# A change to a kernel

A Trainium2 kernel in raw Bass. Each change is traced through the code before it is run; then its result is given, and at the end why.

## The inputs

From the reference program:

~~~python
D_MODEL = 1024
BATCH = 1
SEQ = 1024
DEPTH = 2
DEC_BATCH = 8
DEC_SEQ = 4
PAST_LEN = 4096
PAGE_SIZE = 128
N_MIXERS = 2
N_ATTN_LAYERS = (DEPTH + 1) // 2
N_MLSTM_LAYERS = DEPTH // 2
N_META = 16
EPS = 1e-6
ATT_HEADS = 16
ATT_KV_HEADS = 4
ATT_GROUP = ATT_HEADS // ATT_KV_HEADS
ATT_HEAD_DIM = D_MODEL // ATT_HEADS
WINDOW = 128
ATT_BLOCK = 128
NUM_BUCKETS = 32
MAX_DISTANCE = 128
ML_HEADS = 4
ML_DK = (D_MODEL // 2) // ML_HEADS
ML_DV = D_MODEL // ML_HEADS
ML_CHUNK = 64
GATE_SOFTCAP = 15.0
D_FF = 4 * D_MODEL
kernel_name = "hybrid_swa_sink_mlstm_decoder_step"
~~~

The reference program's inputs, by name, type and shape:

~~~text
x_prompt: float32 [1, 1024, 1024]
x_sample: float32 [8, 4, 1024]
cache_k: float32 [1, 8, 128, 4, 64]
cache_v: float32 [1, 8, 128, 4, 64]
state_C: float32 [1, 8, 4, 128, 256]
state_n: float32 [1, 8, 4, 128]
state_m: float32 [1, 8, 4]
meta_tokens: float32 [16, 1024]
rel_table: float32 [32, 16]
norm_mix: float32 [2, 1024]
norm_mlp: float32 [2, 1024]
attn_w_qkv: float32 [1, 1024, 1536]
attn_q_norm: float32 [1, 64]
attn_k_norm: float32 [1, 64]
attn_sinks: float32 [1, 16]
attn_w_o: float32 [1, 1024, 1024]
mlstm_w_in: float32 [1, 1024, 3072]
mlstm_w_gate: float32 [1, 1024, 8]
mlstm_b_gate: float32 [1, 8]
mlstm_out_norm: float32 [1, 1024]
mlstm_w_out: float32 [1, 1024, 1024]
mlp_w_up: float32 [2, 1024, 4096]
mlp_w_down: float32 [2, 4096, 1024]
~~~

## The kernel

This version passes the check below. Parts that the changes do not touch are left out, as marked.

~~~python
from contextlib import ExitStack
import numpy as np
import concourse.bass as bass
from concourse import mybir
F32 = mybir.dt.float32
F32R = mybir.dt.float32r
ACT = mybir.ActivationFunctionType
ALU = mybir.AluOpType
AX = mybir.AxisListType.X
P = 128
D = 1024
KC = D // P
SEQ, META, NB, NS = 1024, 16, 8, 4
SAMPLE = NB * NS
BLK = 128
NBLK = SEQ // BLK
COL_S = SEQ
COL_M = SEQ + SAMPLE
# ... lines 19 to 22 left out
TILES = NBLK + 1
# ... lines 24 to 122 left out
def build(nc, a, out, scratch):
    with ExitStack() as ctx:
# ... lines 125 to 190 left out
        ps = ctx.enter_context(nc.psum_tensor("ps", [P, 8, 512], F32))
# ... lines 192 to 198 left out
        def sem(name):
            return ctx.enter_context(nc.semaphore(name))
# ... lines 201 to 223 left out
        def raw_target(r):
            return sum(raw_per[r % 2:r + 1:2])
# ... lines 226 to 231 left out
        def split_hi(act, slot, rslot, j, down, raw_wait, outs_wait):
# ... lines 233 to 236 left out
            nc.scalar.activation(unit_view(w_hi, slot, down), raw_unit(j, rslot, down),
                                 ACT.Copy).then_inc(w_hi_ready, 1)
# ... lines 239 to 257 left out
        def chunk_mms(slot, k, kc, cols, bank, hi, lo, k_of, start, stop, w=TG):
# ... lines 259 to 306 left out
        def norm_hi_act(act, m, f, x, h_hi):
            t = norm_cols(m)
            nc.scalar.activation(h_hi[:, f, t], x[:, f, t], ACT.Copy,
# ... lines 310 to 344 left out
        def acc_hi_act(act, m):
            t = norm_cols(m)
            act.wait_ge(norm_acc, acc_base(m + 1))
            nc.scalar.activation(ones_r[:, :], ones, ACT.Copy)
            nc.scalar.activation(acc_hi[:, t], acc[:, t], ACT.Copy).then_inc(acc_hi_ready, 1)
# ... lines 350 to 359 left out
        def norm_pe(pe, m, g):
# ... lines 361 to 366 left out
            elif g == 2 and m != 2:
# ... lines 368 to 437 left out
        def take_x(eng, c, half):
            n = x_rows(c)
            eng.wait_ge(xt_ready, 2 * c + half + 1)
            src = ps[:, turn_banks[c][half], :].rearrange("p (f n) -> p f n", f=4)[:, :, 0:n]
            return x[:, 4 * half:4 * half + 4, c * P:c * P + n], src
        def take_x_act(act, c):
            o, i = take_x(act, c, 0)
            nc.scalar.activation(o, i, ACT.Copy).then_inc(x_by_act, 1)
# ... lines 446 to 458 left out
        def diag_pool(pool):
            for c in range(TILES):
# ... lines 461 to 467 left out
                elif c == 0:
# ... lines 469 to 473 left out
        def first_hi_act(act, g):
            c = slice(g * TG, g * TG + TG)
            for f in range(KC):
                if f % 4 == 0:
                    act.wait_ge((x_by_act, x_by_dve)[f // 4], GROUP_TILES[g])
                nc.scalar.activation(h_hi[:, f, c], x[:, f, c], ACT.Copy, scale=gains[:, gain_of[0], f:f + 1]
# ... lines 480 to 487 left out
        def first_group_pe(pe, u, g, sides=None, between=None):
# ... lines 489 to 508 left out
            elif u == 0:
# ... lines 510 to 547 left out
        def first_sides_pe(pe, k):
            if k == 3:
                qkv_side_pe(pe, 0, 0)
            elif k == 6:
                pe.wait_ge(line_c, 1)
                qkv_side_pe(pe, 0, 1)
            elif k == KC + 1:
                qkv_side_pe(pe, 0, 2)
            elif k in (KC + 3, KC + 5, KC + 7):
# ... lines 557 to 660 left out
        def qkv_side_pe(pe, u, g):
# ... lines 662 to 665 left out
            elif s == 0:
# ... lines 667 to 673 left out
            else:
                pe.wait_ge(out_free, u + 1)
                src = vT
                for t in range(4 * g, min(4 * g + 4, TILES)):
                    n = x_rows(t)
                    last = nc.tensor.transpose(ps[0:n, side_bank(s), (t % 4) * P:(t % 4) * P + P],
                                               src[:, t * P:t * P + n], ident)
# ... lines 681 to 701 left out
        def qkv_act(act):
            for u in range(1, 12):
# ... lines 704 to 706 left out
                elif u == V_LAST:
                    att_first_act(act)
                if u == V_UNITS:
                    act.wait_ge(const_in, 16 * len(small))
                    nc.scalar.activation(head_ones_r[:, :], head_ones, ACT.Copy)
# ... lines 712 to 759 left out
        def turns_pe(pe, n):
# ... lines 761 to 764 left out
                    nr = x_rows(t)
                    nc.tensor.transpose(ps[0:nr, bank, 2 * BLK + P * i:2 * BLK + P * i + P], vT[:, t * P:t * P + nr],
                                        ident)
            elif CACHE_TURNS <= n < CACHE_TURNS + 2:
                t, nr = cache_src[n - CACHE_TURNS]
                for gp in range(2):
                    nc.tensor.transpose(ps[0:nr, bank, 2 * BLK + P * gp:2 * BLK + P * gp + P],
                                        kn[:, gp, t * P:t * P + nr], ident)
        def turns_dve(dve, n):
            src = ps[:, 6 + n % 2, 2 * BLK:4 * BLK]
            if V_TURNS <= n < CACHE_TURNS:
                t0 = 2 * (n - V_TURNS)
                nr, tiles = (P, 2) if t0 + 2 <= NBLK else (LAST, 1)
                nc.vector.tensor_copy(v_tok[0:nr, t0:t0 + tiles, P:2 * P],
                                      src[0:nr, :].rearrange("p (t n) -> p t n", t=2)[:, 0:tiles, :]
                                      ).then_inc(v_taken, 1)
            elif CACHE_TURNS <= n < CACHE_TURNS + 2:
                j = n - CACHE_TURNS
                nr = cache_src[j][1]
                nc.vector.tensor_copy(tokout[j][0:nr, :], src[0:nr, :]).then_inc(cache_c, 1)
        def last_meta_dve(dve):
            dve.wait_ge(v_taken, V_TAKEN)
            nc.vector.tensor_copy(v_meta[:, P:2 * P], v_tok[SAMPLE:LAST, NBLK, P:2 * P]).then_inc(vmeta_done, 1)
        def caches_v(sp):
            for i in range(2):
                src = a["cache_k" if i == 0 else "cache_v"][0]
                sp.dma_start(out[4 + i][0][:, 0:WIN - NS, :, :], src[:, NS:WIN, :, :]).then_inc(kv_out, 16)
            sp.wait_ge(v_taken, V_TAKEN)
            sp.dma_start(out[3][0, 0].rearrange("s h d -> s (h d)"), v_tok[:, NBLK - 1, :]).then_inc(kv_out, 16)
            for b in range(NB):
                sp.dma_start(out[5][0, b, WIN - NS:WIN].rearrange("s h d -> s (h d)"),
                               v_tok[NS * b:NS * b + NS, NBLK, :]).then_inc(kv_out, 16)
        def caches_k(sp):
            sp.wait_ge(cache_c, 2)
            sp.dma_start(out[2][0, 0].rearrange("s h d -> s (h d)"), tokout[0][:, :]).then_inc(kv_out, 16)
            for b in range(NB):
                sp.dma_start(out[4][0, b, WIN - NS:WIN].rearrange("s h d -> s (h d)"),
                               tokout[1][NS * b:NS * b + NS, :]).then_inc(kv_out, 16)
        rel_ext = at("rel_ext", R3 + NBLK * D * 4, [BUCKETS + 1, QH])
        bucket = at("bucket", R3 + NBLK * D * 4 + 64, [BUCKETS + 1, LINE])
        line = at("line", R0 + 35232, [QH, LINE])
        s_bias = at("s_bias", R1, [P, WIN + NS])
        line_in, line_mm, line_c = sem("line_in"), sem("line_mm"), sem("line_c")
        bias_in = sem("bias_in")
        rel_one = sem("rel_one")
        k0_in, first_done, first_free = sem("k0_in"), sem("first_done"), sem("first_free")
        def bias_pool(pool):
            pool.dma_start(bucket[:, :], a["buckets"]).then_inc(line_in, 16)
            pool.dma_start(rel_ext[0:BUCKETS, :], a["rel_table"]).then_inc(line_in, 16)
        def head_of(step, k):
            return 8 * (step // 2) + 4 * (k // 2) + 2 * (step % 2) + k % 2
        def line_src(base, dims):
            return bass.AP(scratch["line"].tensor, base, dims)
        def line_write(sp):
            sp.wait_ge(line_c, 1)
            sp.dma_start(scratch["line"][:, 0:COPIES, :], line[:, :].unsqueeze(1).to_broadcast([QH, COPIES, LINE])
                         ).then_inc(line_out, 16)
        def bias_read(sp):
            sp.wait_ge(line_out, 16)
            sp.wait_ge(x_saved, 32)
            sp.wait_ge(norm_lo, 3 * KC)
            for p0 in range(0, P, COPIES):
                sp.dma_start(bias[p0:p0 + COPIES, :, :],
                             line_src(BLK - 1 - p0, [[LINE - 1, COPIES], [BLK * LINE, QH], [1, 2 * BLK]])
                             ).then_inc(bias_in, 16)
        NG = 4 * TILES
        P_BUFS = 4
        LAG, READY = 4, 2
        SPREAD_AT, BUILD_AT = NG // 2, NG // 2 + 4
        prob = [at(f"prob{i}", (R4, R4 + 4096, R5, R1 + 29216)[i], [P, 4, 2 * BLK]) for i in range(P_BUFS)]
        probT = at("probT", WHI + 4096 * (10 % 4), [P, 2, 4, 2, BLK])
        probT_3 = at("probT_3", WLO + 4096 * (11 % 4), [P, 4, 2, BLK])
        prob_m = at("prob_m", R0 + 36768, [META, 4, META])
        prob_1 = at("prob_1", WLO + 4096 * (10 % 4), [P, 4, 2 * BLK])
        at_s = at_c + 352 + 2048
        stat = at("stat", at_s, [P, P_BUFS, 5, 4])
        esink = at("esink", at_s + 320, [P, P_BUFS, 4])
        o_hi = at("o_hi", R3, [P, KC, TP], F32R)
        o_lo = at("o_lo", R2, [P, KC, TP], F32R)
        s_done, s_taken = sem("s_done"), sem("s_taken")
# ... lines 845 to 850 stand in the diff
        def prob_of(n, rows, k, cols):
            if n == 0:
                return prob_m[rows, k, cols.start - BLK:cols.stop - BLK]
            return (prob_1 if n == 1 else prob[p_buf(n)])[rows, k, cols]
        def probT_of(n):
            return probT_3[:, :, :, :] if n % 3 == 2 else probT[:, n % 3, :, :, :]
        def block_of(n):
            step, b = divmod(n, TILES)
            if b == 0:
                return (COL_M, META), (0, None, 0), BLK, BLK + META, step
            col = BLK * (b - 1)
# ... lines 862 to 867 stand in the diff
            if n >= 2:
                pe.wait_ge(s_taken, n - 1)
            for i in range(2):
                for par in range(2):
                    rows = slice(HD * par, HD * par + HD)
                    bank = 2 * (n % 2) + par
                    lhsT = q[rows, 4 * gp + 2 * ip + i, qc:qc + nq]
                    o = ps[0:nq, bank, 2 * BLK * i:2 * BLK * i + 2 * BLK]
                    if npk == BLK:
                        last = nc.tensor.matmul(o, lhsT, kn[rows, gp, pc:pc + 2 * BLK], start=True, stop=True)
                    else:
                        if npk:
                            nc.tensor.matmul(o[:, k0:BLK], lhsT, kn[rows, gp, pc:pc + npk],
                                             start=True, stop=True)
                        last = nc.tensor.matmul(o[:, BLK:k1], lhsT, kn[rows, gp, qc:qc + nq],
                                                start=True, stop=True)
            last.then_inc(s_done, 1)
        def att_transpose_pe(pe, n):
            (qc, nq), (pc, _, npk), k0, k1, step = block_of(n)
# ... lines 887 to 892 stand in the diff
                    if nk:
                        o = ps[0:nk, bank, (k % 2) * 2 * BLK + part * BLK:][:, 0:nq]
                        last = nc.tensor.transpose(o, prob_of(n, slice(0, nq), k, slice(c0, c0 + nk)),
                                                   ident[0:nq, 0:nq])
            last.then_inc(t_done, 1)
        def att_values_pe(pe, n):
            (qc, nq), (pc, pt, npk), k0, k1, step = block_of(n)
            b = n % TILES
            gp, ip = divmod(step, 2)
            if n >= 2:
                pe.wait_ge(o_taken, n - 1)
            turns_pe(pe, n)
            if n == 0:
                pe.wait_ge(vmeta_done, 1)
            if n == 2 * TILES:
# ... lines 908 to 913 stand in the diff
                    o = ps[HD * par:HD * par + HD, 6 + n % 2, 0:2 * BLK].rearrange("p (i s) -> p i s", i=2)[:, :, 0:nq]
                    v = v_tok[:, t, cols] if t is not None else v_meta[:, cols]
                    if nk:
                        last = nc.tensor.matmul(o, v, probT_of(n)[0:nk, 2 * par:2 * par + 2, part, 0:nq],
                                                start=part == 0 or npk == 0, stop=part == 1)
            last.then_inc(pv_done, 1)
        def att_first_pe(pe, i):
            if i == 0:
                pe.wait_ge(out_free, V_LAST)
                att_scores_pe(pe, 0)
            elif i == 1:
                qkv_side_pe(pe, V_LAST - 1, 0)
            elif i == 2:
                att_scores_pe(pe, 1)
                qkv_side_pe(pe, V_LAST - 1, 1)
            else:
                qkv_side_pe(pe, V_LAST - 1, 2)
        def att_pe(pe):
            for n in range(2, NG + 6, 2):
                if 6 <= n < NG + LAG:
                    att_transpose_pe(pe, n - 4)
                if n == NG:
                    turn_k_pe(pe, 0)
                    turn_k_pe(pe, 1)
                if n == NG + 2:
                    sample_scores_pe(pe)
                if n < NG:
                    if n == 3 * TILES - 1:
                        pe.wait_ge(qk_normed, 30)
                    att_scores_pe(pe, n)
                    att_scores_pe(pe, n + 1)
                if n == 2:
                    pe.wait_ge(qk_ln, 30)
                    pe.wait_ge(out_free, V_LAST + 1)
                    att_transpose_pe(pe, 0)
                    att_transpose_pe(pe, 1)
                if 6 <= n < NG + LAG:
                    att_transpose_pe(pe, n - 3)
                if n >= 6:
                    att_values_pe(pe, n - 5)
                if 4 <= n < NG + LAG:
                    att_values_pe(pe, n - 4)
                if n == NG:
                    turn_k_pe(pe, 2)
                    turn_k_pe(pe, 3)
        def att_softmax_dve(dve, n):
            (qc, nq), (pc, _, npk), k0, k1, step = block_of(n)
            b3 = p_buf(n)
            st = stat[0:nq, b3, :, :]
            dve.wait_ge(s_done, n + 1)
            if n >= P_BUFS:
                dve.wait_ge(t_done, n - P_BUFS + 1)
            if n == 3:
                dve.wait_ge(out_free, V_LAST + 1)
            if n == P_BUFS:
                dve.wait_ge(qk_sum, 30)
            src = ps[0:nq, 2 * (n % 2):2 * (n % 2) + 2, :].rearrange("p b (i s) -> p (b i) s", i=2)
            pr = prob_of(n, slice(0, nq), slice(0, 4), slice(k0, k1))
            for k in range(4):
                last = nc.vector.tensor_tensor_reduce(
                    out=pr[:, k, :], in0=src[:, k, k0:k1], in1=bias[0:nq, head_of(step, k), k0:k1], scale=-1.0,
                    scalar=nsinks[0:nq, 4 * step + k:4 * step + k + 1], op0=ALU.add, op1=ALU.min,
                    accum_out=st[:, 1, k:k + 1])
            last.then_inc(s_taken, 1)
        def att_logit_pool(pool, n):
            (qc, nq), (pc, _, npk), k0, k1, step = block_of(n)
            st = stat[0:nq, p_buf(n), :, :]
            pool.wait_ge(s_taken, n + 1)
            nc.gpsimd.tensor_tensor(st[:, 2, :], sinks[0:nq, 4 * step:4 * step + 4], st[:, 1, :], ALU.add
                                    ).then_inc(logit_done, 1)
        def att_exp_act(act, n):
            (qc, nq), (pc, _, npk), k0, k1, step = block_of(n)
            b3 = p_buf(n)
            st = stat[0:nq, b3, :, :]
            act.wait_ge(s_taken, n + 1)
            for k in range(4):
                pr = prob_of(n, slice(0, nq), k, slice(k0, k1))
                nc.scalar.activation(pr, pr, ACT.Exp, scale=-1.0, bias=st[:, 1, k:k + 1],
                                     accum_out=st[:, 3, k:k + 1])
            act.wait_ge(logit_done, n + 1)
            nc.scalar.activation(esink[0:nq, b3, :], st[:, 2, :], ACT.Exp).then_inc(exp_done, 1)
        def att_den_pool(pool, n):
            nq = block_of(n)[0][1]
            b3 = p_buf(n)
            st = stat[0:nq, b3, :, :]
            pool.wait_ge(exp_done, n + 1)
            nc.gpsimd.tensor_tensor(st[:, 3, :], st[:, 3, :], esink[0:nq, b3, :], ALU.add).then_inc(den_done, 1)
        def att_den_dve(dve, n):
            nq = block_of(n)[0][1]
            st = stat[0:nq, p_buf(n), :, :]
            dve.wait_ge(den_done, n + 1)
            nc.vector.reciprocal(st[:, 4, :], st[:, 3, :]).then_inc(rden_done, 1)
        def att_scale_pool(pool, n):
            (qc, nq), (pc, _, npk), k0, k1, step = block_of(n)
            b3 = p_buf(n)
            pool.wait_ge(rden_done, n + 1)
            pr = prob_of(n, slice(0, nq), slice(0, 4), slice(k0, k1))
            nc.gpsimd.tensor_tensor(pr, pr, stat[0:nq, b3, 4, :].unsqueeze(2).to_broadcast([nq, 4, k1 - k0]),
                                    ALU.mult).then_inc(prob_ready, 1)
        def att_pT_act(act, n):
            (qc, nq), (pc, _, npk), k0, k1, step = block_of(n)
            act.wait_ge(t_done, n + 1)
            if n >= 3:
# ... lines 1017 to 1028 stand in the diff
            c = 4 * gp + 2 * ip
            src = ps[:, 6 + n % 2, 0:2 * BLK].rearrange("p (i s) -> p i s", i=2)[:, :, 0:nq]
            return src, o_hi[:, c:c + 2, qc:qc + nq], o_lo[:, c:c + 2, qc:qc + nq]
        def att_o_dve(dve, n):
            src, hi, lo = o_views(n)
            dve.wait_ge(pv_done, n + 1)
            nc.vector.tensor_copy(hi, src).then_inc(o_hi_done, 1)
            turns_dve(dve, n)
            dve.wait_ge(o_hi_done, n + 1)
            nc.vector.tensor_tensor(lo, src, hi.bitcast(F32), ALU.subtract).then_inc(o_taken, 1)
        def att_first_act(act):
            qkv_side_act(act, V_LAST - 1, (0,))
            att_exp_act(act, 0)
            qkv_side_act(act, V_LAST - 1, (1,))
            att_exp_act(act, 1)
            qkv_side_act(act, V_LAST - 1, (2,))
        def att_act(act):
            for n in range(READY + 1, NG + LAG):
                if n in (3, 4):
                    att_pT_act(act, n - 3)
                if n >= LAG + 2:
                    att_pT_act(act, n - LAG)
                if n <= NG:
                    att_exp_act(act, n - 1)
                if n == NG + 1:
                    turn_k_act(act, 3)
        def att_first_dve(dve):
            dve.wait_ge(bias_in, 16 * 8)
            att_softmax_dve(dve, 0)
            qkv_side_dve(dve, V_LAST - 1, (0,))
            att_softmax_dve(dve, 1)
            att_den_dve(dve, 0)
            qkv_side_dve(dve, V_LAST - 1, (1,))
            split_lo_static(dve, V_LAST + AHEAD)
            att_den_dve(dve, 1)
            qkv_side_dve(dve, V_LAST - 1, (2,))
        def att_dve(dve):
            for n in range(2, NG + 6, 2):
                if n == SPREAD_AT:
# ... lines 1068 to 1073 stand in the diff
                    turn_k_dve(dve, 0)
                    turn_k_dve(dve, 1)
                if READY < n <= NG:
# ... lines 1077 to 1082 stand in the diff
                    turn_k_dve(dve, 2)
                if n < NG:
                    att_den_dve(dve, n)
                if n == CACHE_TURNS + LAG + 1:
                    last_meta_dve(dve)
            sample_softmax_dve(dve)
            sample_scale_dve(dve)
        SK = WIN + SAMPLE
        k_raw = at("k_raw", R1 + 544, [P, NB, KH * HD])
        kcT = at("kcT", R1 + 544 + 8192, [P, 2, NB, WIN])
        v_c = at("v_c", R1 + 544 + 16384, [P, NB, KH * HD])
        q_big = at("q_big", R1 + 544 + 24576, [P, 2, NB, 2 * P // NS])
        pnT = at("pnT", R1 + 544 + 24576, [SAMPLE, 4, P])
        used_bias = R0 + 8608 + 9216
        sb_new = at("sb_new", used_bias, [P, 4, SK])
        s_prob = at("s_prob", used_bias + 2560, [P, 4, SK])
        pcT = at("pcT", used_bias + 5120, [P, 4, P])
        s_stat = at("s_stat", used_bias + 7168, [P, 6, 4])
        s_sink = at("s_sink", at_s + 320 + 64 + 64, [P, 2])
        small += [(s_sink[64 * half:64 * half + 64, 0:1],
                   bass.AP(a["attn_sinks"].tensor, 0, [[1, QH], [0, NS], [1, 1]])) for half in range(2)]
        kc_in, q_spread, sb_built = sem("kc_in"), sem("q_spread"), sem("sb_built")
        s_turns, k_copied = sem("sample_pe"), sem("k_copied")
        ss_dve, ss_exp = sem("sample_softmax"), sem("ss_exp")
        sp_copied = sem("sp_copied")
        so_hi, so_lo = sem("so_hi"), sem("so_lo")
        def sample_loads(sp):
            sp.wait_ge(out_ready, 12)
            sp.dma_start(k_raw[:, :, :], a["cache_k"][0].rearrange("b s h d -> s b (h d)")).then_inc(kc_in, 16)
            sp.dma_start(v_c[:, :, :], a["cache_v"][0].rearrange("b s h d -> s b (h d)")).then_inc(kc_in, 16)
            sp.wait_ge(line_out, 16)
            for half in range(2):
                sp.dma_start(s_bias[64 * half:64 * half + 64, :],
                               line_src(BLK - 1, [[BLK * LINE, QH], [LINE - 1, NS], [1, WIN + NS]])
                               ).then_inc(kc_in, 16)
        def spread_dve(dve):
            dve.wait_ge(out_ready, 12)
            nc.vector.memset(o_hi[:, :, T:TP].bitcast(F32), 0.0)
            nc.vector.memset(o_lo[:, :, T:TP].bitcast(F32), 0.0)
            nc.vector.memset(q_big[:, :, :, :], 0.0).then_inc(q_spread, 1)
            dve.wait_ge(q_spread, 1)
            for gp in range(2):
                for par in range(2):
                    g = 2 * gp + par
                    rows = slice(HD * par, HD * par + HD)
                    dst = q_big[rows, gp, :, 16 * g:16 * g + 16].rearrange("p b (c i) -> p b c i", i=NS)
                    src = q[rows, 4 * gp:4 * gp + 4, COL_S:COL_M].rearrange("p c (b i) -> p b c i", i=NS)
                    nc.vector.tensor_copy(dst, src).then_inc(q_spread, 1)
        def turn_k_pe(pe, j):
            if j == 0:
                pe.wait_ge(kc_in, 64)
                pe.wait_ge(s_taken, NG - 1)
            elif j == 2:
                pe.wait_ge(k_copied, 2)
            for i in range(4):
                b = 4 * (j % 2) + i
                last = nc.tensor.transpose(ps[:, j % 2, P * i:P * i + P],
                                           k_raw[:, b, P * (j // 2):P * (j // 2) + P], ident)
            last.then_inc(s_turns, 1)
        def turn_k_dve(dve, j):
            dve.wait_ge(s_turns, j + 1)
            nc.vector.tensor_copy(kcT[:, j // 2, 4 * (j % 2):4 * (j % 2) + 4, :],
                                  ps[:, j % 2, :].rearrange("p (b s) -> p b s", b=4)).then_inc(k_copied, 1)
        def turn_k_act(act, j):
            act.wait_ge(s_turns, j + 1)
            nc.scalar.activation(kcT[:, j // 2, 4 * (j % 2):4 * (j % 2) + 4, :],
                                 ps[:, j % 2, :].rearrange("p (b s) -> p b s", b=4), ACT.Copy).then_inc(k_copied, 1)
        def sample_bias_pool(pool):
            pool.wait_ge(kc_in, 64)
            pool.wait_ge(s_taken, 2 * TILES)
            nc.gpsimd.memset(sb_new[:, :, WIN:SK], NEG).then_inc(sb_built, 1)
            nc.gpsimd.tensor_copy(sb_new[:, :, 0:WIN], s_bias[:, 0:WIN].unsqueeze(1).to_broadcast([P, 4, WIN])
                                  ).then_inc(sb_built, 1)
            for b in range(NB):
                pool.wait_ge(sb_built, 2 + b)
                rows = slice(64 * (b % 2), 64 * (b % 2) + 64)
                nc.gpsimd.tensor_copy(sb_new[rows, b // 2, WIN + NS * b:WIN + NS * b + NS],
                                      s_bias[rows, WIN:WIN + NS]).then_inc(sb_built, 1)
            pool.wait_ge(sb_built, 2 + NB)
        def sample_scores_pe(pe):
            pe.wait_ge(s_taken, NG)
# ... lines 1164 to 1212 left out
        def sample_copy_act(act):
            act.wait_ge(s_turns, 6)
            nc.scalar.activation(pcT[:, :, :], ps[:, 7, :].rearrange("p (t r) -> p t r", t=4), ACT.Copy
# ... lines 1216 to 1228 left out
        def sample_o(gp, par):
            rows = slice(HD * par, HD * par + HD)
            src = ps[rows, 6, 256 * gp:256 * gp + 256].rearrange("p (b h c i) -> p b h c i", b=NB, h=2, i=NS)
            hi, lo = (o[rows, 4 * gp:4 * gp + 4, COL_S:COL_M].rearrange("p c (b i) -> p b c i", i=NS)
                      for o in (o_hi, o_lo))
            return src[:, :, par], hi, lo
        def sample_o_act(act):
            act.wait_ge(s_turns, 7)
            for k in range(4):
                src, hi, lo = sample_o(k % 2, k // 2)
                nc.scalar.activation(hi, src, ACT.Copy).then_inc(so_hi, 1)
        def sample_o_dve(dve):
            for k in range(4):
                src, hi, lo = sample_o(k % 2, k // 2)
                dve.wait_ge(so_hi, 2 * (k // 2) + 2)
                nc.vector.tensor_tensor(lo, src, hi.bitcast(F32), ALU.subtract).then_inc(so_lo, 1)
# ... lines 1245 to 1250 left out
        def reload_x(sp):
            sp.wait_ge(s_taken, NG)
# ... lines 1253 to 1267 left out
        def wo_pe(pe):
            pe.wait_ge(w_lo_ready, U_WO + 1)
            pe.wait_ge(o_taken, NG - TILES + 4)
            group_pe(pe, U_WO, N_WO, 0, o_hi, o_lo, TG)
            pe.wait_ge(o_taken, NG - TILES + 7)
            group_pe(pe, U_WO, N_WO, 1, o_hi, o_lo, TG)
            pe.wait_ge(o_taken, NG)
# ... lines 1275 to 1300 left out
        up_ready, prod, up_taken, added, fac_lo, ring_lo_ready = s_done, t_done, s_taken, o_taken, logit_done, rden_done
        act_sqd, fac_hi, ring_hi_ready, t_made, w_sum = exp_done, pT_ready, qk_rstd, prob_ready, sb_built
        ring_in = [kc_in, bias_in]
        SHARED = {"ring_hi_ready": 3 * (V_LAST - V_UNITS), "w_sum": 2 + NB, "ring_in0": 64, "ring_in1": 16 * 8}
        def since(name, layer, count):
            return count + (SHARED.get(name, NG) + layer * PER_LAYER[name])
# ... lines 1307 to 1396 left out
        def ring_unit_hi(act, layer, i, j, in_count, done):
            act.wait_ge(ring_in[RAW_OF[j]], since(f"ring_in{RAW_OF[j]}", layer, in_count))
            for k, hi, lo in unit_parts(j):
                last = nc.scalar.activation(hi, raw_unit8(j)[:, k, :], ACT.Copy)
# ... lines 1401 to 1411 left out
        def prod_hi(act, layer, i, m):
# ... lines 1413 to 1416 left out
            elif name == "P1":
# ... lines 1418 to 1420 left out
            elif m < 7:
                act.wait_ge(up_ready, since("up_ready", layer, i * 4 + 4))
            elif m < RING:
# ... lines 1424 to 1426 left out
            nc.scalar.activation(ring_prod(m)[0], raw_block(p, kh, fh), ACT.Copy).then_inc(ring_hi_ready, 1)
# ... lines 1428 to 1434 left out
        def weight_sum_pool(pool, layer, i, p, n):
# ... lines 1436 to 1441 left out
            elif n == 1:
                pool.wait_ge(ring_lo_ready, since("ring_lo_ready", layer, split_of("P7")))
                nc.gpsimd.tensor_tensor(a21, a22, a21, ALU.subtract).then_inc(w_sum, 1)
            elif n == 2:
# ... lines 1446 to 1458 left out
        def factor_hi(act, layer, i, idx, f, entry):
            if f in T_OF:
                act.wait_ge(t_made, since("t_made", layer, i * 8 + (4 * idx + T_OF[f] + 1)))
            elif f == 0:
# ... lines 1463 to 1467 left out
            nc.scalar.activation(f_hi[:, f, idx, 0:half_cols(layer)], factor_src(layer, f), ACT.Copy
# ... lines 1469 to 1474 left out
        def t_pool(pool, layer, i, idx, n):
# ... lines 1476 to 1481 left out
            elif n == 1:
# ... lines 1483 to 1485 left out
            elif n == 2:
# ... lines 1487 to 1569 left out
        def mlp_act(act, layer, u0, n0, prefetch, norm=None):
# ... lines 1571 to 1581 left out
            for j in range(4):
                if j == 0:
                    act.wait_ge(prod, since("prod", layer, i * NPROD))
                    act.wait_ge(act_sqd, since("act_sqd", layer, 4 * i + 1))
                    nc.scalar.activation(act_hi[:, 0, t], act_sq[0][:, t], ACT.Copy).then_inc(up_done, 1)
# ... lines 1587 to 1639 left out
        def mlp_dve(dve, layer, u0, n0, x, prefetch, norm=None, takes=None, units=8):
# ... lines 1641 to 1648 left out
            for j in range(4):
# ... lines 1650 to 1663 left out
                elif j > 1:
# ... lines 1665 to 1722 left out
        def product_pe(pe, layer, i, m):
# ... lines 1724 to 1734 left out
            elif name == "P2" and p == 0:
# ... lines 1736 to 1899 left out
        SK_STEP, SK_OUT, SK_HI, SK_LO = NG, 16, 1, 8
# ... lines 1901 to 2022 left out
        def bc_load(pool, c):
            if c == 1:
                pool.wait_ge(out_ready, N_OUT - 1)
            elif c == 2:
                pool.wait_ge(og_out, 16 * (KC - 1))
            elif c == 4:
# ... lines 2029 to 2138 left out
        def in_dve(dve):
            for c in range(24):
# ... lines 2141 to 2159 left out
                elif c < 8:
                    times_rstd(grp(qk[:, c, :]), n, DK ** -0.5)
                elif c < 16:
# ... lines 2163 to 2191 left out
        def hview(bank, n, rows=P):
# ... lines 2193 to 2213 left out
        def first_keys_pe(pe, g):
            if g == 0:
                keys_pe(pe, 0)
            elif g == 1:
# ... lines 2218 to 2421 left out
        def y_tok_act(act, c):
            act.wait_ge(r_ready, c)
            for h in range(MH):
                last = nc.scalar.activation(y_tok[:, h, :], ps[:, h, 0:DV], ACT.Copy, scale=yst[:, 4, h:h + 1])
            last.then_inc(ytok_ready, 1)
        def y_hi_act(act, c):
            act.wait_ge(y_ready, c)
            nc.scalar.activation(y_hi[:, :, BLK * (c - 1):BLK * c], y_g[:, :, :], ACT.Copy).then_inc(yhi_ready, 1)
# ... lines 2430 to 2474 left out
        def s_out_act(act):
# ... lines 2476 to 2483 left out
            nc.scalar.activation(y_s[:, :], ps[:, 7, 0:DV], ACT.Copy, scale=sc[:, 6:7]).then_inc(s_y, 1)
# ... lines 2485 to 2506 left out
        def s_hi_act(act):
            act.wait_ge(s_gated, 1)
            nc.scalar.activation(y_hi[:, :, SC], y_gs[:, :, :], ACT.Copy).then_inc(s_hi, 1)
# ... lines 2510 to 2521 left out
        def stack_k_act(act):
            act.wait_ge(sk_in, 16 * len(small) + 16 * 8)
            nc.scalar.activation(k_hl[:, :, :], k_f[:, :, :], ACT.Copy).then_inc(sk_hi, 1)
        def stack_v_act(act):
            act.wait_ge(cup_ready, 4 * TILES)
            nc.scalar.activation(v_hl[:, :, 0:VH], v_f[:, :, :], ACT.Copy).then_inc(sk_hi, 1)
# ... lines 2528 to 2657 left out
        Y_OLD, Y_HALF, Y_PAIR = 0, 5, 14
# ... lines 2659 to 2666 left out
        def y_free(pe, i):
# ... lines 2668 to 2670 left out
            elif i < Y_PAIR + 2:
# ... lines 2672 to 2678 left out
        def y_turn_pe(pe, i):
# ... lines 2680 to 2685 left out
            elif i < Y_PAIR:
# ... lines 2687 to 2719 left out
        def y_old_act(act, g):
            act.wait_ge(y_t, Y_OLD + g + 1)
            src = ps[:, y_bank(g), :].rearrange("p (t n) -> p t n", t=2)
            if g < 4:
                ins = nc.scalar.activation(y_st[:, 2 * g:2 * g + 2, 768:D], src, ACT.Copy)
            else:
                ins = nc.scalar.activation(y_st[96:P, NBLK, 768:D], src[96:P, 0, :], ACT.Copy)
# ... lines 2727 to 2731 left out
        def y_half_act(act, t):
            o, src = y_half(act, t)
            nc.scalar.activation(o, src, ACT.Copy).then_inc(y_act, 1)
        def y_half_dve(dve, t):
            o, src = y_half(dve, t)
            nc.vector.tensor_copy(o, src).then_inc(y_dve, 1)
        def y_pair_act(act, g):
            act.wait_ge(y_t, Y_PAIR + g + 1)
            src = ps[:, y_bank(Y_PAIR + g), :].rearrange("p (t n) -> p t n", t=2)
            if g < 4:
                ins = nc.scalar.activation(y_st[:, 2 * g:2 * g + 2, 512:768], src, ACT.Copy)
            else:
                ins = nc.scalar.activation(y_st[0:SAMPLE, NBLK, 512:768], src[0:SAMPLE, 0, :], ACT.Copy)
# ... lines 2745 to 2795 left out
        def _(sp):
            load_x(sp)
            for r in range(U_MLP0 // 2):
# ... lines 2799 to 2802 left out
                if r == 1:
                    x_save(sp, 0, 6)
                    for dst, src in small:
                        sp.dma_start(dst, src, allow_slow_non_contiguous=True).then_inc(const_in, 16)
# ... lines 2807 to 2846 left out
        def _(pool):
# ... lines 2848 to 2852 left out
            for n in range(NG + 1):
                if n:
                    att_den_pool(pool, n - 1)
                if n < NG:
# ... lines 2857 to 2960 left out
~~~

## The check

Each version is built for the chip and then run in the instruction-level simulator with its race detector on. The run must end, and the outputs must be finite and agree with the reference within bounds. A version can fail by a data race, a semaphore race, a deadlock, NaN or inf, wrong values, a read of memory that it has not written, or a refusal by the build. The simulator fills memory that was never written with NaN and refuses most reads of bytes that still belong to an earlier tile.

## Change 1, to the kernel above

~~~diff
--- before.py
+++ after.py
@@ -845,6 +845,7 @@
         logit_done, exp_done = sem("logit_done"), sem("exp_done")
         den_done, rden_done, prob_ready = sem("den_done"), sem("rden_done"), sem("prob_ready")
         t_done, pT_ready, pv_done = sem("t_done"), sem("pT_ready"), sem("pv_done")
+        pT_last = sem("pT_last")
         o_hi_done, o_taken, vmeta_done = sem("o_hi_done"), sem("o_taken"), sem("vmeta_done")
         def p_buf(n):
             return (0, 1, 3, 2)[n % P_BUFS]
@@ -862,6 +863,8 @@
             if b == 1:
                 return (col, BLK), (COL_M, None, META), BLK - META, 2 * BLK, step
             return (col, BLK), (col - BLK, b - 2, BLK), 0, 2 * BLK, step
+        def full_rounds(n):
+            return sum(j % TILES >= 2 for j in range(n))
         def att_scores_pe(pe, n):
             (qc, nq), (pc, _, npk), k0, k1, step = block_of(n)
             gp, ip = divmod(step, 2)
@@ -887,6 +890,8 @@
             pe.wait_ge(prob_ready, n + 1)
             if n >= 1:
                 pe.wait_ge(pT_ready, n)
+            if full_rounds(n) >= 1:
+                pe.wait_ge(pT_last, full_rounds(n))
             for k in range(4):
                 bank = 4 + k // 2
                 for part, (c0, nk) in enumerate(((k0, npk), (BLK, nq))):
@@ -908,6 +913,8 @@
                 pe.wait_ge(v_taken, V_TAKEN)
                 pe.wait_ge(vmeta_done, 2)
             pe.wait_ge(pT_ready, n + 1)
+            if full_rounds(n + 1) >= 1:
+                pe.wait_ge(pT_last, full_rounds(n + 1))
             for part, (t, nk) in enumerate(((pt, npk), (b - 1 if b else None, nq))):
                 for par in range(2):
                     cols = slice((2 * gp + par) * HD, (2 * gp + par) * HD + HD)
@@ -1017,12 +1024,20 @@
                 act.wait_ge(pv_done, n - 2)
             src = ps[:, 4:6, :].rearrange("p b (i c s) -> p (b i) c s", i=2, c=2)
             if npk == BLK:
-                nc.scalar.activation(probT_of(n), src, ACT.Copy).then_inc(pT_ready, 1)
+                nc.scalar.activation(probT_of(n)[:, 0:3, :, :], src[:, 0:3, :, :], ACT.Copy).then_inc(pT_ready, 1)
             else:
                 if npk:
                     nc.scalar.activation(probT_of(n)[0:npk, :, 0, 0:nq], src[0:npk, :, 0, 0:nq], ACT.Copy)
                 nc.scalar.activation(probT_of(n)[0:nq, :, 1, 0:nq], src[0:nq, :, 1, 0:nq], ACT.Copy
                                      ).then_inc(pT_ready, 1)
+        def att_pT_dve(dve, n):
+            if block_of(n)[1][2] != BLK:
+                return
+            dve.wait_ge(t_done, n + 1)
+            if n >= 3:
+                dve.wait_ge(pv_done, n - 2)
+            src = ps[:, 5, 2 * BLK:4 * BLK].rearrange("p (c s) -> p c s", c=2)
+            nc.vector.tensor_copy(probT_of(n)[:, 3, :, :], src).then_inc(pT_last, 1)
         def o_views(n):
             (qc, nq), _, _, _, step = block_of(n)
             gp, ip = divmod(step, 2)
@@ -1068,6 +1083,8 @@
                     spread_dve(dve)
                 if n >= 6:
                     att_o_dve(dve, n - 6)
+                if 6 <= n < NG + LAG:
+                    att_pT_dve(dve, n - 4)
                 if n < NG:
                     att_softmax_dve(dve, n)
                 if n == NG:
@@ -1077,6 +1094,8 @@
                     att_den_dve(dve, n - 1)
                 if n < NG:
                     att_softmax_dve(dve, n + 1)
+                if 6 <= n < NG + LAG:
+                    att_pT_dve(dve, n - 3)
                 if n >= 6:
                     att_o_dve(dve, n - 5)
                 if n == NG:
~~~

### Trace

1. The diff in order:
 - Hunk 1 adds semaphore `pT_last`.
 - Hunk 2 adds the helper `full_rounds(n)`, the number of j < n with `j % TILES >= 2`.
 - Hunk 3 has `att_transpose_pe` wait on `pT_last`; it writes banks 4 and 5.
 - Hunk 4 has `att_values_pe` wait on `pT_last`; it reads `probT_of(n)`.
 - Hunk 5 cuts the ACT copy of a full round to heads 0:3, and adds `att_pT_dve`, which copies head 3 from bank 5, columns 256:512.
 - Hunks 6 and 7 put `att_pT_dve(n - 4)` and `(n - 3)` into `att_dve`.

2. Does `full_rounds` match the rounds that increment? TILES = 9 and NG = 36. `block_of` gives npk = 0 for b = 0 (its tuple carries 0), 16 for b = 1, and 128 for b >= 2. `att_pT_dve` returns early unless npk is 128. So full_rounds(2) = 0, full_rounds(3) = 1, full_rounds(9) = 7, full_rounds(11) = 7, full_rounds(12) = 8 and full_rounds(36) = 28. The DVE calls cover n - 4 = 2, 4, ..., 34 and n - 3 = 3, 5, ..., 35, because the guard admits 6 through 38. Rounds 0 and 1 are not full and need no call. There are 28 increments and the largest wait is 28, so the counts agree.

3. Does the head 3 view hold the right data? The transpose writes `ps[0:nk, bank, (k % 2) * 2 * BLK + part * BLK:]` with `bank = 4 + k // 2`. For k = 3 this is bank 5, columns 256:384 for part 0 and 384:512 for part 1. The DVE source `ps[:, 5, 2 * BLK:4 * BLK]`, rearranged with c = 2, is [128, 2, 128]. The destination `probT_of(n)[:, 3, :, :]` is [128, 2, 128] in both layouts, since `probT_3` and `probT[:, n % 3]` are both [P, 4, 2, BLK]. ACT covers k = 0, 1, 2. The slices are disjoint and together complete, so the values are whole.

4. Are the operands legal? DVE reads fp32 PSUM and writes fp32 SBUF. The sliced ACT source `src[:, 0:3, :, :]` has a uniform step of 256 over k, across the boundary between banks 4 and 5. The old copy had the same form with four heads. Nothing here breaks an access rule.

5. Could DVE and PE wait on each other? First trip, n = 6.
 - PE issues transpose(2), scores(6), scores(7), transpose(3), values(1), values(2).
 - DVE issues `att_o_dve(0)`, `att_pT_dve(2)`, softmax(6), den(5), softmax(7), `att_pT_dve(3)`, `att_o_dve(1)`, den(6).
 - transpose(2) needs pT_ready 2 and no pT_last. `att_pT_dve(2)` needs t_done 3, which that gives, and then pT_last = 1.
 - softmax(7) needs t_done 4, hence transpose(3), which needs pT_last 1; that increment stands earlier on DVE.
 - `att_pT_dve(3)` needs t_done 4 and pv_done 1, the latter from values(0) in PE trip 4.
 - values(2) needs pT_last 1 and o_taken 1, both supplied already. This trip closes.

6. Middle trip, n = 20. PE's transpose(16) needs pT_last full_rounds(16) = 12, whose last increment is `att_pT_dve(15)` in DVE trip 18. That call needs t_done 16 from transpose(15) and pv_done 13 from values(12), both already behind in PE order. transpose(17) needs 13, from `att_pT_dve(16)`, which stands before softmax(21). ACT's `att_pT_act(16)` needs t_done 17, independent of any later DVE step. No cycle appears.

7. Last trips. At n = 38, transpose(34) and transpose(35) need pT_last 26 and 27, from rounds 33 and 34. DVE serves round 33 in trip 36 and round 34 early in trip 38. values(35) runs in PE trip 40 and needs 28, from round 35 late in DVE trip 38. That call needs pv_done 33, from values(32) in trip 36. The pipeline drains.

8. Who can overwrite `probT` or banks 4 and 5 while DVE is using them? The buffer repeats every three rounds, and `att_pT_dve(n)` waits pv_done n - 2, so values(n - 3) has completed its read. For the banks, the next transpose waits both `pT_ready` n and the `pT_last` count through n - 1. After the last round, values(35) waits for both. Each engine's copy is fenced from PE on both sides. The reused name `fac_hi = pT_ready` still receives one increment per round, 36 in all, so the `since` bases hold. `pT_last` has increments from DVE only.

9. Are the two copies fenced from each other? ACT has `act.wait_ge(t_done, n + 1)` and `pv_done, n - 2`. DVE has `dve.wait_ge(t_done, n + 1)` and `dve.wait_ge(pv_done, n - 2)`. Neither waits on the other's increment: DVE never waits `pT_ready` in this path, and `att_pT_act` as printed never waits `pT_last`. At round 2 both are released by t_done = 3.

10. What do they share? ACT reads k = 0 and 1 in bank 4 and k = 2 in bank 5, columns 0:256, on partitions 0 to 127. DVE reads k = 3 in bank 5, columns 256:512, on the same partitions. The bytes differ but bank 5 and all four quadrants are common. The Trainium skill on PSUM says that ScalarE and VectorE on one bank and quadrant at once raise `PSUM_COLLISION`, reads against reads and disjoint columns included, with readers mostly getting wrong data. Before the change, only ACT read banks 4 and 5 in this phase.

11. Could data dependence still order them? For round 2, DVE reaches `att_pT_dve(2)` after `att_o_dve(0)`, which needs only values(0) and hence pT_ready 1. ACT reaches `att_pT_act(2)` after `att_exp_act(4)`, which needs s_taken 5, already done in DVE trip 4. Nothing makes one copy finish before the other starts, and the same holds in each of the 28 full rounds. Elsewhere the kernel keeps the engines apart: `turn_k_dve(2)` takes bank 0 and `turn_k_act(3)` bank 1, while `sample_o_dve` waits `so_hi` per pair of rows, so ACT and DVE sit in different quadrants of bank 6. The new split has no such separation.

12. One more name is taken from the 256 semaphores on the core, of which some are reserved. The other declarations are largely left out, so the total cannot be formed, and no finding rests on it.

13. Weighing: counts, shapes, values and progress all hold. The fault that stands is the unordered ACT and DVE access to bank 5 on the same partitions, met at round 2. The forecast is a PSUM bank conflict reported as a data race; the remaining doubt is whether the detector counts two reads at disjoint columns.

Verdict before the run: it fails with a data race (chance of passing: 10 in 100).

### Result

The version failed with a data race.

~~~text
PsumBankConflict: PSUM bank conflict (core 0): DVE READ(ps) and the earlier Activation READ(ps) both use PSUM bank 5, partitions 0-31, and nothing orders them: the earlier instruction is Activation instruction #173 and engine DVE is only synchronized with Activation instructions through #172.
Prior Instruction I-1872 : ACT Activation wait:S[t_done]>=3 out=[dt.float32@probT_3_109_set:[[1024, 128], [1, 768]]] in=[dt.float32@ps_set+2048:[[4096, 128], [1, 768]], 0, 1, 0] func=ActivationFunctionType.Copy  update:S[pT_ready]++1
Current Instruction I-3898 : DVE TensorCopy wait:S[t_done]>=3 out=[dt.float32@probT_3_109_set+768:[[1024, 128], [1, 256]]] in=[dt.float32@ps_set+2816:[[4096, 128], [1, 256]]]  update:S[pT_last]++1
~~~

## Trying a fix

Steps 9 to 11 found it: in round 2, Activation I-1872 and DVE I-3898, both released by `t_done` 3, read bank 5. A repair must separate or order them; splitting at the boundary, bank 4 for ACT and bank 5 for DVE, adds no wait.

~~~diff
--- before.py
+++ after.py
@@ -1025,5 +1025,5 @@
             src = ps[:, 4:6, :].rearrange("p b (i c s) -> p (b i) c s", i=2, c=2)
             if npk == BLK:
-                nc.scalar.activation(probT_of(n)[:, 0:3, :, :], src[:, 0:3, :, :], ACT.Copy).then_inc(pT_ready, 1)
+                nc.scalar.activation(probT_of(n)[:, 0:2, :, :], src[:, 0:2, :, :], ACT.Copy).then_inc(pT_ready, 1)
             else:
                 if npk:
@@ -1037,6 +1037,6 @@
             if n >= 3:
                 dve.wait_ge(pv_done, n - 2)
-            src = ps[:, 5, 2 * BLK:4 * BLK].rearrange("p (c s) -> p c s", c=2)
-            nc.vector.tensor_copy(probT_of(n)[:, 3, :, :], src).then_inc(pT_last, 1)
+            src = ps[:, 5, :].rearrange("p (k c s) -> p k c s", k=2, c=2)
+            nc.vector.tensor_copy(probT_of(n)[:, 2:4, :, :], src).then_inc(pT_last, 1)
         def o_views(n):
             (qc, nq), _, _, _, step = block_of(n)
~~~

In full rounds ACT now reads only bank 4 and DVE only bank 5, together all four heads. Rounds with fewer keys still read both banks on ACT, but their transposes wait for the previous `pT_last`, so ACT follows DVE there. Counts and waits are unchanged, hence no new deadlock is expected. The remaining risk is a second fault hidden by the first, in left-out lines that reuse `probT` or these banks. Chance of passing: 88 in 100.

The patched version passed the check.

The passing run confirms the cut at the bank edge, with counts and progress intact; the patched version was not run on a chip. The patch cures the fault without a new wait and gives up only the three-to-one share: DVE now copies heads 2 and 3. On "their transposes wait for the previous `pT_last`": rounds 0 and 1 do not, because `full_rounds(n)` is 0 and no DVE copy precedes them.

## Why change 1 failed

The Trainium skill's PSUM page decides the case: two engines on one bank and 32-partition quadrant must be kept apart in time, reads included. Before the change ACT alone evacuated banks 4 and 5, and `t_done` and `pT_ready` ordered it against the transposes, so no wait between two readers was needed.

A chip would be exposed too. By the skill page, accesses that overlap in time raise `PSUM_COLLISION`, and the readers mostly get wrong data. Both copies of a round wait for the same `t_done` count and not for each other, so they can overlap; the failing version was not run on a chip.

The trace in hindsight. The forecast was right. Steps 9 and 10 decided it, and step 11 named round 2, the round in the message. The recount agrees: 28 full rounds, `full_rounds(16)` = 12, `full_rounds(34)` = 26, and `values(35)` in PE trip 40. The result settles the doubt in step 13, since the checker does count two reads at disjoint columns. Step 12 rested on left-out declarations and said so. Progress, argued in steps 5 to 7, was not shown by the failing run; the patched version, with the same waits and counts, ran to the end.

To carry over. When a PSUM evacuation is split between ScalarE and VectorE, map each slice to its bank and 32-partition quadrant. If both engines touch the same bank and quadrant, look for a wait, or a chain of waits, that orders the two accesses, even where both only read and the columns are disjoint.
